# A change to a kernel

A Trainium2 kernel in raw Bass for eight cores. Each change is traced through the code before it is run; then its result is given, and at the end why.

## The inputs

From the reference program:

~~~python
D_MODEL = 1024
BATCH = 8
SEQ = 8192
DEPTH = 1
EPS = 1e-6
D_FF = 2816
A_WIDTH = 1024
A_GROUPS = 8
A_GROUP_DIM = A_WIDTH // A_GROUPS
A_CHUNK = 128
B_HEADS = 4
B_KEY_DIM = D_MODEL // 2
B_VAL_DIM = D_MODEL
B_HEAD_K = B_KEY_DIM // B_HEADS
B_HEAD_V = B_VAL_DIM // B_HEADS
B_GATE_RANK = 16
B_GATE_TAU = 16.0
B_CHUNK = 64
IN_SIZES = (A_WIDTH, A_WIDTH,
            B_KEY_DIM, B_KEY_DIM,
            B_VAL_DIM, B_VAL_DIM,
            B_GATE_RANK,
            2 * D_MODEL)
D_IN = sum(IN_SIZES)
kernel_name = "hybrid_gmlp_gla_macaron_block"
def setup_inputs(seed: int = 0) -> dict:
    key = jax.random.key(seed)
    ks = iter(jax.random.split(key, 32))
    L = DEPTH
    def w(shape, fan_in):
        return jax.random.normal(next(ks), shape, jnp.float32) * fan_in ** -0.5
    def gain(shape):
        return 1.0 + 0.1 * jax.random.normal(next(ks), shape, jnp.float32)
    def small(shape, scale):
        return scale * jax.random.normal(next(ks), shape, jnp.float32)
    return {
        "x": jax.random.normal(next(ks), (BATCH, SEQ, D_MODEL), jnp.float32),
        "ffn1_norm": gain((L, D_MODEL)),
        "ffn1_w_in": w((L, D_MODEL, 2 * D_FF), D_MODEL),
        "ffn1_w_out": w((L, D_FF, D_MODEL), D_FF),
        "mix_norm": gain((L, D_MODEL)),
        "w_in": w((L, D_MODEL, D_IN), D_MODEL),
        "b_gate": small((L, 2 * D_MODEL), 0.1),
        "a_ln_gain": gain((L, A_WIDTH)),
        "a_ln_bias": small((L, A_WIDTH), 0.02),
        "a_w_s": w((L, A_GROUPS, A_CHUNK, A_CHUNK), A_CHUNK),
        "a_b_s": gain((L, A_GROUPS, A_CHUNK)),
        "b_w_alpha": w((L, B_GATE_RANK, B_KEY_DIM), B_GATE_RANK),
        "b_b_alpha": small((L, B_KEY_DIM), 0.5),
        "b_head_norm": gain((L, B_HEADS, B_HEAD_V)),
        "w_proj_a": w((L, A_WIDTH, D_MODEL), A_WIDTH),
        "w_proj_b": w((L, B_VAL_DIM, D_MODEL), B_VAL_DIM),
        "w_o": w((L, D_MODEL, D_MODEL), D_MODEL),
        "ffn2_norm": gain((L, D_MODEL)),
        "ffn2_w_in": w((L, D_MODEL, 2 * D_FF), D_MODEL),
        "ffn2_w_out": w((L, D_FF, D_MODEL), D_FF),
        "final_norm": gain((D_MODEL,)),
    }
~~~

## The kernel

This version passes the check below. Parts that the changes do not touch are left out, as marked.

~~~python
import bisect
import numpy as np
from contextlib import ExitStack
import concourse.bass as bass
import concourse.mybir as mybir
from concourse.bass_utils import run_bass_kernel_spmd
F32 = mybir.dt.float32
BF16 = mybir.dt.bfloat16
AF = mybir.ActivationFunctionType
ALU = mybir.AluOpType
D = 1024
DFF = 2816
NF = DFF // 128
T = 512
# ... lines 15 to 19 left out
NRING = 5
# ... lines 21 to 31 left out
class Op:
    __slots__ = ("eng", "fn", "deps", "idx", "signal", "sigidx", "dma", "sem", "semval",
                 "cost", "lat", "tab", "dcost", "order", "start", "end", "alloc", "pts", "prio")
class Prog:
    ENGS = ("pe", "act", "dve", "pool", "sp")
# ... lines 37 to 44 left out
    def add(self, eng, fn, reads=(), writes=(), dma_sem=None, cost=100, lat=0, tab=None, dcost=0,
            alloc=(), after=(), prio=None):
        i = len(self.ops)
        deps = set(after)
        for k in reads:
            w = self.lw.get(k)
            if w is not None:
                deps.add(w)
        for k in writes:
            w = self.lw.get(k)
            if w is not None:
                deps.add(w)
            r = self.rd.get(k)
            if r:
                deps.update(r)
        for k in writes:
            self.lw[k] = i
            self.rd[k] = []
        for k in reads:
            if k in self.rd:
                self.rd[k].append(i)
            else:
                self.rd[k] = [i]
        deps.discard(i)
        op = Op()
        op.eng, op.fn, op.deps, op.idx = eng, fn, deps, i
        op.signal, op.sigidx = False, -1
        op.dma = dma_sem is not None
        op.sem, op.semval = dma_sem, 0
        op.cost, op.lat, op.tab, op.dcost = cost, lat, tab, dcost
        op.order = -1
        op.start = op.end = 0
        op.alloc = list(alloc)
        op.pts = {k for k in list(reads) + list(writes) if isinstance(k, PT)}
        op.prio = i if prio is None else prio
        for p in op.pts:
            p.ops.append(i)
            p.left += 1
        self.ops.append(op)
        return i
    def schedule(self):
        ops = self.ops
        n = len(ops)
        succ = [[] for _ in range(n)]
        left = [0] * n
        for op in ops:
            left[op.idx] = len(op.deps)
            for d in op.deps:
                succ[d].append(op.idx)
# ... lines 94 to 113 left out
        allocs = [h for h in heads if ops[h[1]].alloc]
# ... lines 115 to 118 left out
        while done < n:
# ... lines 120 to 127 left out
            for e in self.ENGS:
                if e in cache:
                    pick = cache[e]
                else:
# ... lines 132 to 136 left out
                    for pr, j in ready[e]:
                        if pr > cap and (e != "pool" or not ops[j].dma or pr > edge + self.DMA_AHEAD):
                            continue
                        s, banks = max(t, rt[j]), None
                        if e == "pe":
                            k = len(ops[j].alloc)
# ... lines 143 to 145 left out
                            if k:
                                s, banks = max(s, fb[k + spare - 1][0]), [b for _, b in fb[:k]]
# ... lines 148 to 160 left out
            for p, b in zip(op.alloc, banks or ()):
# ... lines 162 to 172 left out
            if op.dma:
# ... lines 174 to 179 left out
            order[e].append(op)
# ... lines 181 to 196 left out
    def finalize(self):
        ops = self.ops
        self.schedule()
        for e in self.ENGS:
            for op in self.order[e]:
                if op.dma:
# ... lines 203 to 205 left out
        for op in ops:
            keep = set()
            for d in op.deps:
# ... lines 209 to 211 left out
                keep.add(d)
# ... lines 213 to 217 left out
        seen = {e: {x: 0 for x in self.ENGS} for e in self.ENGS}
        clock = {}
        for op in self.seq:
            known = seen[op.eng]
            need = {}
            keep = set()
            for d in sorted(op.deps, key=lambda i: -pos[i]):
                o = ops[d]
                if o.dma:
                    keep.add(d)
# ... lines 228 to 232 left out
            for e, (v, d) in need.items():
                if any(clock[d2].get(e, 0) >= v for e2, (v2, d2) in need.items() if e2 != e):
                    continue
                keep.add(d)
# ... lines 237 to 241 left out
            for d in keep:
                if not ops[d].dma:
                    ops[d].signal = True
            c = dict(known)
            if not op.dma:
# ... lines 247 to 255 left out
    def emit(self, nc, es):
# ... lines 257 to 259 left out
        for e in self.ENGS:
            n = self.sig_cnt[e] // EPOCH + 1
            eng_sems[e] = [es.enter_context(nc.semaphore(f"e_{e}_{k}")) for k in range(n)]
        dma_sems = {name: es.enter_context(nc.semaphore(f"d_{name}")) for name in self.dma_cnt}
        block = es.enter_context(nc.Block())
        def run(engname, e):
            waited = {}
            table = None
            tail = {op.sem for op in self.order["sp"][-2:]}
# ... lines 269 to 273 left out
            for k, op in enumerate(self.order[engname]):
                if engname == "sp" and k == len(self.order["sp"]) - 2:
                    close([name for name in self.dma_cnt if name not in tail])
                need = {}
                for d in op.deps:
                    o = ops[d]
                    if o.dma:
# ... lines 281 to 299 left out
                if op.dma:
# ... lines 301 to 303 left out
            if engname == "sp":
                close(list(self.dma_cnt))
        @block.tensor
        def _(e):
            run("pe", e)
        @block.scalar
        def _(e):
            run("act", e)
        @block.vector
        def _(e):
            run("dve", e)
        @block.gpsimd
        def _(e):
            run("pool", e)
        @block.sync
        def _(e):
            run("sp", e)
# ... lines 321 to 325 left out
def build_nc(n_tok=SEQ):
    assert n_tok % T == 0
    n_pass = n_tok // T
# ... lines 329 to 331 left out
    def dram_in(name, shape):
        return nc.dram_tensor(name, list(shape), F32, kind="ExternalInput").ap()
    x_d = dram_in("x", (n_pass, 8, 128, T))
    w_src = {
        "f1i": dram_in("w_f1i", (11, 128, 4096)),
# ... lines 337 to 341 left out
    wst2_d = dram_in("w_f1s", (2, 4, 128, 1024))
    walr_d = dram_in("walr", (128, 256))
    cols_d = dram_in("cols", (128, 96))
# ... lines 345 to 348 left out
    y_d = nc.dram_tensor("y", [n_pass, 8, 128, T], F32, kind="ExternalOutput").ap()
    x2_d = nc.dram_tensor("s_x2", [8, 128, T], F32, kind="Internal").ap()
    w_scr = {k: nc.dram_tensor("s_" + k, list(v.shape[:-1]) + [v.shape[-1] + 64], BF16,
                               kind="Internal").ap()[:, :, 0:v.shape[-1]] for k, v in w_src.items()}
    def sb(name, shape, dt):
        return es.enter_context(nc.sbuf_tensor("sb_" + name, list(shape), dt))
    layout = [("x0", 16), ("x1", 16), ("h0", 8), ("h1", 8), ("B", 22), ("u", 8), ("mt", 8), ("vb", 8),
# ... lines 356 to 363 left out
    class Buf:
        def __init__(self, start, dt, chunk, shift=0):
            self.g, self.dt, self.n = at_g[start] + shift if isinstance(start, str) else start, dt, chunk
            self.size = chunk * (4 if dt is F32 else 2) // 1024
        def ap(self, c=0, k=1):
            if self.dt is F32:
                o = self.g * 256 + c * self.n
                return arena[:, o:o + k * self.n]
            o = self.g * 512 + c * self.n
            return arena_b[:, o:o + k * self.n]
        def key(self, c=0, k=1):
            a = self.g + c * self.size
            return [("A", i) for i in range(a, a + k * self.size)]
    X = [Buf("x0", F32, T), Buf("x1", F32, T), Buf("EE", F32, T)]
    H = [Buf("h0", BF16, T), Buf("h1", BF16, T), Buf("u", BF16, T, 44)]
    BB = [Buf("B", BF16, T), Buf("u", BF16, T), Buf("u", BF16, T, 22)]
    XR = Buf("u", F32, T, 44)
    WST = [Buf("u", F32, 1024, 22), Buf("EE", F32, 1024)]
    TMP = Buf("B", F32, T, 16)
    G = Buf("B", F32, 1024)
    Gh = Buf("B", F32, 512)
    U = Buf("u", BF16, T)
    MT = Buf("mt", BF16, T)
    V = Buf("vb", BF16, 512)
    OGT = Buf("og", BF16, T)
    EE = Buf("EE", F32, T)
    OG = Buf("EE", BF16, 1024)
    AT = Buf("at", F32, T)
    SQ = Buf("sq", F32, T)
    ACC = Buf("acc", F32, T)
    SQB = Buf("sqb", BF16, T)
    SQ0, SQ1 = Buf("u", BF16, T), Buf("u", F32, T, 8)
    ALR = Buf("alr", BF16, T)
    RS = [Buf("rstd", F32, T), Buf("tabA", F32, T), Buf("tabA", F32, T, 2)]
    RH = Buf("h1", F32, T, 6)
# ... lines 399 to 403 left out
    RING = [Buf(at_g["ring"] + 8 * i, BF16, 4096) for i in range(NRING)]
# ... lines 405 to 408 left out
    ones_b = sb("ones_b", (128, 128), BF16)
    smask = sb("smask", (128, T), F32)
    cols = sb("cols", (128, 96), F32)
# ... lines 412 to 414 left out
    CN_F1, CN_MX, CN_F2, CN_FIN, CN_BG, CN_HG = 0, 8, 16, 24, 32, 48
# ... lines 416 to 426 left out
    def pa(p, a=0, z=512):
        return ps[p.bank][:, a:z]
# ... lines 429 to 431 left out
    def c_dve(n, k=1, fast=1):
        return k * (95 + n / 0.96 / fast)
# ... lines 434 to 439 left out
    def pe(items, reads, writes, n=512, start=True, stop=True, alloc=(), after=()):
        items = [(o, list(pp)) for o, pp in items]
        k = sum(len(pp) for _, pp in items)
        def fn(e):
            ins = None
            for o, pp in items:
                m = len(pp)
                oa = o()
                for i, (l, r) in enumerate(pp):
                    ins = e.matmul(oa, l, r, start=start and i == 0, stop=stop and i == m - 1)
            return ins
        return P.add("pe", fn, reads, writes, cost=c_mm(n, k), lat=PE_LAT, alloc=alloc, after=after)
    def act(fn, reads, writes, n=512, k=1, tab=None, cost=None, after=()):
        return P.add("act", fn, reads, writes, cost=cost or c_act(n, k), lat=75, tab=tab, after=after)
    def dve(fn, reads, writes, n=512, k=1, fast=1, after=()):
        return P.add("dve", fn, reads, writes, cost=c_dve(n, k, fast), lat=90, after=after)
    def pool(fn, reads, writes, cost):
        return P.add("pool", fn, reads, writes, cost=cost, lat=60)
    DMA_PLAIN, DMA_CAST = 1 / 335.0, 1 / 280.0
    def dma(eng, out, in_, reads, writes, sem, nbytes, cast=False, after=()):
        return P.add(eng, lambda e: e.dma_start(out=out, in_=in_), reads, writes, dma_sem=sem,
                     cost=550 if eng == "pool" else 60, dcost=nbytes * (DMA_CAST if cast else DMA_PLAIN),
                     after=after)
    bg = []
    def step(n=1):
        for _ in range(min(n, len(bg))):
# ... lines 466 to 468 left out
    seen = set()
    casts = []
    def next_slot():
        slot = state["wcnt"] % NRING
        state["wcnt"] += 1
        return slot
    def stream(kind, j, after=(), dst=None, store=True):
        src, scr = w_src[kind][j], w_scr[kind][j]
        n = src.shape[-1]
        slot = next_slot() if dst is None else None
        buf, q = (RING[slot], f"{slot}") if dst is None else (dst, f"e{dst.g}")
        d = buf.ap()[:, 0:n]
        if (kind, j) not in seen:
            seen.add((kind, j))
            dma("pool", d, src, [], buf.key(), f"wc{q}", 128 * n * 4, cast=True, after=after)
            if store:
                dma("sp", scr, d, buf.key(), [("scr", kind, j)], f"ws{q}", 128 * n * 2)
        else:
            dma("sp", d, scr, [("scr", kind, j), ("scr", kind, j, 0)], buf.key(), f"w{q}", 128 * n * 2, after=after)
        return slot if dst is None else dst
    def stream_staged(kind, j, hook=None, at=1):
        slot = next_slot()
        loads = []
        del casts[:]
        seen.add((kind, j))
        for g in range(4):
            loads.append(dma("sp", WST[j].ap(g), wst2_d[j, g], [], WST[j].key(g),
                             f"wst{j}{g}", 524288))
            kk = Buf(RING[slot].g, BF16, 1024).key(g)
            casts.append(act(lambda e, g=g: e.copy(out=RING[slot].ap()[:, g * 1024:(g + 1) * 1024], in_=WST[j].ap(g)),
                             WST[j].key(g), kk, n=1024))
            if g == at and hook:
                hook()
        return slot, loads
    def store_w(slot, kind, j, after=()):
        dma("sp", w_scr[kind][j], RING[slot].ap(), RING[slot].key(), [("scr", kind, j)], f"ws{slot}", 1048576,
            after=after)
    def convert(name, after):
        i = MW[name]
        seen.add(("mw", i))
        dma("pool", w_scr["mw"][i], w_src["mw"][i], [], [("scr", "mw", i)], f"cv{i}", 2097152, cast=True, after=after)
    def convert_p(j, after):
        i = MW[f"p{j}"]
        seen.add(("mw", i))
# ... lines 513 to 515 left out
        dma("pool", scr[:, 0:2048], src[:, 0:2048], [], [("scr", "mw", i, 0)], f"pc{j}", 1048576, cast=True,
            after=after)
        dma("sp", pst.ap(), src[:, 2048:4096], [], pst.key(), f"ps{j % 2}", 1048576, after=after if j < 2 else ())
        for kc in range(8):
            act(lambda e, kc=kc: e.activation(
                out=half.ap()[:, kc * 256:(kc + 1) * 256], in_=pst.ap()[:, kc * 256:(kc + 1) * 256],
                func=AF.Copy, scale=cols[:, CN_HG + kc:CN_HG + kc + 1]),
                pst.key() + [("cols",)], half.key(), n=256)
        dma("sp", scr[:, 2048:4096], half.ap(), half.key(), [("scr", "mw", i)], f"pw{j % 2}", 524288)
    def stream_p(j):
        i = MW[f"p{j}"]
        slot = next_slot()
        seen.add(("mw", i))
        src = w_src["mw"][i]
        half = Buf(RING[slot].g, BF16, 2048)
        pst = Buf("B", F32, 2048, 8 * (j % 2))
        dma("pool", half.ap(0), src[:, 0:2048], [], half.key(0), f"pc{slot}", 1048576, cast=True,
            after=state["hold"])
        dma("sp", pst.ap(), src[:, 2048:4096], [], pst.key(), f"ps{j % 2}", 1048576, after=state["hold"])
        def scale(e):
            ins = None
            for kc in range(8):
                ins = e.tensor_scalar(out=half.ap(1)[:, kc * 256:(kc + 1) * 256],
                                      in0=pst.ap()[:, kc * 256:(kc + 1) * 256],
                                      scalar1=cols[:, CN_HG + kc:CN_HG + kc + 1], scalar2=1.0,
# ... lines 541 to 545 left out
    def mws(name):
        new = ("mw", MW[name]) not in seen
        if name[0] == "p":
            slot = stream_p(int(name[1])) if new else stream("mw", MW[name])
            return slot, RING[slot].ap().rearrange("p (g k n) -> p g k n", g=2, k=8)
        slot = stream("mw", MW[name], after=state["hold"] if new and name != "g0" else ())
        return slot, wview(slot, 8, 512)
    def wview(slot, k, n):
        return RING[slot].ap()[:, 0:k * n].rearrange("p (k n) -> p k n", k=k)
    def v(fn, r, w, n=512):
        return dve(fn, r, w, n=n)
    def setup0():
        v(lambda e: e.memset(ones_b[:], 1.0), [], [("ones",)])
        v(lambda e: e.memset(negh, -0.5), [], [("negh",)], n=8)
        v(lambda e: e.memset(neg16, -0.5), [], [("negh",)], n=16)
        act(lambda e: e.activation(out=small[:, 176:180], in_=negh, func=AF.Exp), [("negh",)], [("warm",)],
            n=4, tab=TAB_EXP)
    def setup():
# ... lines 564 to 569 left out
        dma("sp", u_st, umask_d, [], k_u, "c2", 65536)
        dma("sp", walr_st, walr_d, [], k_w, "c3", 131072)
        dma("sp", wal_st, wal_d, [], k_wal, "c4", 262144)
        dma("sp", wst_st, wst_d, [], k_ws, "c5", 524288)
        dma("sp", bs_st, bs_d, [], k_bs, "c6", 524288)
# ... lines 575 to 608 left out
        for part in range(3):
# ... lines 610 to 612 left out
            for half in range(2):
                pe([(lambda p=pp[half]: pa(p), [(ones_b[:], hi[:, half * 512:(half + 1) * 512])])],
                   [("ones",)] + k_hi, [pp[half]], start=part == 0, stop=part == 2,
                   alloc=[pp[half]] if part == 0 else ())
        def tabf(e):
            ins = None
            for g in range(8):
                ins = e.scalar_tensor_tensor(
                    out=TABA.ap()[:, g * 128:(g + 1) * 128], in0=pa(pp[g // 4], (g % 4) * 128, (g % 4 + 1) * 128),
                    scalar=cols[:, CN_LB + g:CN_LB + g + 1], in1=bs_st[:, g * 128:(g + 1) * 128],
                    op0=ALU.mult, op1=ALU.add)
# ... lines 624 to 628 left out
    NSETS = [([0, 1, 2, 3], ACC), ([0, 1], ACC), ([2], Buf("sq", F32, T, 6)), (range(7), ACC)]
    def norm_sq(b, c, ns=0, quick=False, after=(), late=()):
        tiles, acc = NSETS[ns]
        i = tiles[c % len(tiles)]
        buf = SQ1 if ns == 3 else SQ
        sq, ksq = (acc.ap(), acc.key()) if c == 0 else (buf.ap(i), buf.key(i))
        act(lambda e: e.activation(out=sq, in_=X[b].ap(c), func=AF.Square), X[b].key(c), ksq, after=after)
        if c > 0:
            o, ko = (SQB.ap(), SQB.key()) if c == 7 and quick else (acc.ap(), acc.key())
            dve(lambda e: e.tensor_tensor(out=o, in0=acc.ap(), in1=sq, op=ALU.add), acc.key() + ksq, ko, after=late)
# ... lines 639 to 643 left out
    def norm_head(r=0, ns=0, quick=False):
        if not quick:
            acc = NSETS[ns][1]
            dve(lambda e: e.tensor_reduce(out=nrm[:, 0:16], in_=acc.ap().rearrange("p (b t) -> p b t", t=32),
                                          axis=mybir.AxisListType.X, op=ALU.add, apply_transpose=True),
# ... lines 649 to 655 left out
            dve(lambda e: e.tensor_reduce(out=nrm[0:32, 64:80],
                                          in_=nrm[0:32, 0:64].rearrange("p (q b) -> p b q", q=4),
                                          axis=mybir.AxisListType.X, op=ALU.add),
                [("nrm", 0), ("nrm", 1)], [("nrm", 2)], n=64)
            sm = nrm[0:32, 64:80]
            pool(lambda e: e.tensor_scalar(out=sm, in0=sm, scalar1=1.0 / D, scalar2=EPS, op0=ALU.mult, op1=ALU.add),
# ... lines 662 to 674 left out
        pe([(lambda: pa(p), [(ones_b[:], SQB.ap())])], [("ones",)] + SQB.key(), [p], alloc=[p])
        rstd_of(p, r)
    def norm_finish(b, cn, hb=None, r=0, ns=0, quick=False):
        def one(c):
            src = X[b].ap(c)
            dst, key = (src, X[b].key(c)) if hb is None else (H[hb].ap(c), H[hb].key(c))
            dve(lambda e: e.scalar_tensor_tensor(
                out=dst, in0=src, scalar=cols[:, cn + c:cn + c + 1], in1=RS[r].ap(), op0=ALU.mult, op1=ALU.mult),
                X[b].key(c) + RS[r].key() + [("cols",)], key, n=560)
        return [lambda: norm_head(r, ns, quick)] + [lambda c=c: one(c) for c in range(8)]
    def raw_in(b, cn, hb, c, eng):
        g = cols[:, cn + c:cn + c + 1]
        if eng == "act":
            act(lambda e: e.activation(out=H[hb].ap(c), in_=X[b].ap(c), func=AF.Copy, scale=g),
                X[b].key(c) + [("cols",)], H[hb].key(c), n=560)
        else:
            return dve(lambda e: e.tensor_scalar(out=H[hb].ap(c), in0=X[b].ap(c), scalar1=g, scalar2=1.0,
                                                 op0=ALU.mult, op1=ALU.mult),
                       X[b].key(c) + [("cols",)], H[hb].key(c), fast=1.7)
    def load_x(p, b=None, src=None, after=(), cc=range(8), q="sp"):
        b = p % 2 if b is None else b
        last = None
        for c in cc:
            s_ = x_d[p, c] if src is None else src[c]
            last = dma(q, X[b].ap(c), s_, [] if src is None else [("x2s", c)], X[b].key(c), f"x{b}{c}",
                       128 * T * 4, after=after)
        return last
    def store_y(p, c, after=()):
        b = p % 2
        dma("sp", y_d[p, c], X[b].ap(c), X[b].key(c), [("y", b, c)], f"y{b}{c}", 128 * T * 4, after=after)
    def dense(p, pairs, wkeys, keys, cuts=None):
        cuts = [0] + list(cuts or []) + [len(pairs)]
        for a, z in zip(cuts[:-1], cuts[1:]):
            kk = [k for x in keys[a:z] for k in x]
            last = pe([(lambda a=a, z=z: pa(p), pairs[a:z])], wkeys + kk, [p], start=a == 0, stop=z == len(pairs),
                      alloc=[p] if a == 0 else ())
        return last
    def HK(hb):
        return [H[hb].key(c) for c in range(8)]
    def ffn_evict(ba, bb, B, c, r, late=False):
        i = next_at()
        if r is None:
            act(lambda e: e.activation(out=AT.ap(i), in_=pa(ba), func=AF.Silu), [ba], AT.key(i), tab=TAB_SILU)
            dve(lambda e: e.tensor_tensor(out=B.ap(c), in0=pa(bb), in1=AT.ap(i), op=ALU.mult),
                [bb] + AT.key(i), B.key(c))
            return
        dve(lambda e: e.tensor_tensor(out=AT.ap(i), in0=pa(ba), in1=RS[r].ap(), op=ALU.mult),
            [ba] + RS[r].key(), AT.key(i))
        act(lambda e: e.activation(out=AT.ap(i), in_=AT.ap(i), func=AF.Silu), AT.key(i), AT.key(i), tab=TAB_SILU)
        if late:
            dve(lambda e: e.tensor_tensor(out=B.ap(c), in0=pa(bb), in1=AT.ap(i), op=ALU.mult),
                [bb] + AT.key(i), B.key(c))
            return
        i2 = next_at()
        dve(lambda e: e.tensor_tensor(out=AT.ap(i2), in0=pa(bb), in1=RS[r].ap(), op=ALU.mult),
            [bb] + RS[r].key(), AT.key(i2))
        dve(lambda e: e.tensor_tensor(out=B.ap(c), in0=AT.ap(i), in1=AT.ap(i2), op=ALU.mult),
            AT.key(i) + AT.key(i2), B.key(c))
    def ffn_in(hb, slot, j, B, r=None, late=False):
        W = RING[slot].ap().rearrange("p (g k n) -> p g k n", g=4, k=8)
        wk = Buf(RING[slot].g, BF16, 1024)
        last = None
        for jj in range(2):
            tiles = []
            for g in (2 * jj, 2 * jj + 1):
                p = PT()
                last = dense(p, [(W[:, g, kc, :], H[hb].ap(kc)) for kc in range(8)], wk.key(g), HK(hb))
                tiles.append(p)
# ... lines 743 to 757 stand in the diff
        return last
    def ffn_row(slot, m, B, cut=True):
        W = slot.ap()[:, 0:NF * 128].rearrange("p (k n) -> p k n", k=NF)
        p = PT()
        last = dense(p, [(W[:, kc, :], B.ap(kc)) for kc in range(NF)], slot.key(), [B.key(c) for c in range(NF)],
                     ((14, 18, 20, 21) if m == 0 else (18,) if m == 1 else None) if cut else None)
        return p, last
    def ffn_out(b, slot, m, B, ns=0, quick=False, scale=None):
        p, last = ffn_row(RING[slot], m, B, ns == 0)
        if scale is not None:
            dve(lambda e: e.tensor_tensor(out=pa(p), in0=pa(p), in1=scale.ap(), op=ALU.mult), [p] + scale.key(), [p])
        dve(lambda e: e.scalar_tensor_tensor(
            out=X[b].ap(m), in0=pa(p), scalar=0.5, in1=X[b].ap(m), op0=ALU.mult, op1=ALU.add),
            [p] + X[b].key(m), X[b].key(m))
        norm_sq(b, m, ns, quick)
        return last
    def ffn_out2(slot, m, B):
        i = m % 4
        dma("sp", XR.ap(i), x_d[2, m], [], XR.key(i), f"xr{i}", 262144)
        p, last = ffn_row(RING[slot], m, B, False)
        dve(lambda e: e.scalar_tensor_tensor(
            out=XR.ap(i), in0=pa(p), scalar=0.5, in1=XR.ap(i), op0=ALU.mult, op1=ALU.add),
            [p] + XR.key(i), XR.key(i))
        dma("sp", x2_d[m], XR.ap(i), XR.key(i), [("x2s", m)], f"xs{i}", 262144)
        return last
    def ffn(b, hb, kin, kout, hooks=None):
        hooks = hooks or {}
        for j in range(11):
            ffn_in(hb, stream(kin, j), j, BB[0])
        flush()
        for m in range(8):
            ffn_out(b, stream(kout, m), m, BB[0])
            if m in hooks:
                hooks[m]()
    def ffn_last(b, hb):
        for j in range(11):
            (ffn_in_wide if j == 0 else ffn_in)(hb, stream("f2i", j), j, BB[0], 0)
        sl = [RING[stream("f2o", m)] if m < 5 else stream("f2o", m, dst=Buf("u", BF16, 4096, 8 * (m - 5)))
              for m in range(8)]
        YT = Buf("u", F32, T, 24)
        yl = y_d[n_pass - 1].rearrange("c p n -> (c p n)")
        def piece(a, z):
            n = z - a
            end = z == T
            ph = PT()
            for m in range(8):
# ... lines 804 to 806 left out
                for k0, k1 in zip(cuts[:-1], cuts[1:]):
                    pe([(lambda p=p: pa(p, 0, n), [(W[:, kc, :], BB[0].ap(kc)[:, a:z]) for kc in range(k0, k1)])],
                       sl[m].key() + [k for c in range(k0, k1) for k in BB[0].key(c)], [p], n=n,
                       start=k0 == 0, stop=k1 == NF, alloc=[p] if k0 == 0 else ())
                xs = X[b].ap(m)[:, a:z]
                kx = [("xp", m, a)]
                dve(lambda e, p=p, xs=xs: e.scalar_tensor_tensor(
                    out=xs, in0=pa(p, 0, n), scalar=0.5, in1=xs, op0=ALU.mult, op1=ALU.add),
                    [p] + X[b].key(m), kx, n=n)
# ... lines 816 to 822 left out
                if end and m > 5:
                    sq, ksq = Buf("sq", BF16, T).ap(m)[:, 0:n], Buf("sq", BF16, T).key(m)
# ... lines 825 to 828 left out
                    if m == 6:
                        pe([(lambda: pa(ph, 0, n), [(ones_b[:], SQB.ap()[:, 0:n])])], [("ones",)] + SQB.key(), [ph],
                           n=n, alloc=[ph], stop=False)
                    pe([(lambda: pa(ph, 0, n), [(ones_b[:], sq)])], [("ones",)] + ksq, [ph], n=n, start=False,
# ... lines 833 to 839 left out
                if m > 0:
                    t, kt_ = (SQB.ap()[:, 0:n], SQB.key()) if m == (5 if end else 7) else (ACC.ap()[:, 0:n],
                                                                                                   ACC.key())
                    dve(lambda e, t=t, oi=oi: e.tensor_tensor(out=t, in0=ACC.ap()[:, 0:n], in1=oi, op=ALU.add),
                        ACC.key() + ko, kt_, n=n)
                gain("act" if end else "pool")
            if not end:
                pe([(lambda: pa(ph, 0, n), [(ones_b[:], SQB.ap()[:, 0:n])])], [("ones",)] + SQB.key(), [ph], n=n,
                   alloc=[ph])
# ... lines 849 to 853 left out
            def scaled(m, k):
                src = X[b].ap(m, k).rearrange("p (c n) -> p c n", c=k)[:, :, a:z]
# ... lines 856 to 864 left out
            for h in range(2):
                o = 1024 * a + 512 * n * h
                dma("sp", yl[o:o + 512 * n].rearrange("(p c) -> p c", p=128),
# ... lines 868 to 871 left out
    def decay_alr(hb):
        p = PT()
        def fn(e):
            ins = None
            for kc in range(8):
                j = kc % 4
                ins = e.matmul(ps[p.bank][32 * j:32 * j + 32, :], walr[:, kc, :], H[hb].ap(kc),
                               start=kc < 4, stop=kc >= 4, tile_position=(0, 32 * j))
            return ins
        P.add("pe", fn, [("walr",)] + [k for x in HK(hb) for k in x], [p], cost=640, lat=PE_LAT, alloc=[p])
# ... lines 882 to 884 left out
        for q in range(1, 4):
            o, ko = (t, AT.key(i)) if q < 3 else (ALR.ap()[0:32, :], [("alr", 0)] + ALR.key())
            dve(lambda e, q=q, o=o: e.tensor_tensor(out=o, in0=pa(p)[32 * q:32 * q + 32, :], in1=t, op=ALU.add),
# ... lines 888 to 894 left out
        decay_ps[:] = [PT() for _ in range(4)]
        pp = list(decay_ps)
# ... lines 897 to 903 left out
        return lambda: P.add("pe", heads, ALR.key() + [("wal4",)], pp, cost=430, lat=PE_LAT, alloc=pp)
    decay_ps = []
    def decay_head(h, par):
# ... lines 907 to 913 left out
        dve(lambda e: e.tensor_tensor_scan(out=E2, data0=smask[:], data1=AT.ap(i), initial=0.0,
                                           op0=ALU.mult, op1=ALU.add),
# ... lines 916 to 929 left out
    def feat(slot, W, lo, hb):
        p = PT()
        dense(p, [(W[:, kc, lo:lo + 128], H[hb].ap(kc)) for kc in range(8)], RING[slot].key(), HK(hb))
        return p
    def tok(slot, W, s, hb):
        p = PT()
        dense(p, [(H[hb].ap(kc)[:, s * 128:(s + 1) * 128], W[:, kc, :]) for kc in range(8)],
              RING[slot].key(), HK(hb))
        return p
    def mix_k(hb):
        slot, W = mws("k")
        for h in range(4):
# ... lines 942 to 944 left out
            if h % 2 == 1:
                state["tk"] = P.add("sp", lambda e, h=h: e.dma_start_transpose(
# ... lines 947 to 950 left out
        slot, W = mws("q")
# ... lines 952 to 957 left out
    def scores(s):
        tk = slice(s * 128, (s + 1) * 128)
        p = PT()
        pe([(lambda h=h: pa(p, h * 128, (h + 1) * 128), [(MT.ap(4 + h)[:, tk], MT.ap(h)[:, tk])]) for h in range(4)],
           MK + MQ, [p], n=128, alloc=[p])
# ... lines 963 to 965 left out
    def state_step(s, par):
# ... lines 967 to 969 left out
        for hp in range(2):
            p = PT()
            pe([(lambda h=h, p=p: pa(p, (h % 2) * 256, (h % 2) * 256 + 256),
                 [(KTv[:, h, s, :], V.ap(2 * s + h // 2)[:, (h % 2) * 256:(h % 2) * 256 + 256])])
                for h in (2 * hp, 2 * hp + 1)], KT.key(hp) + V.key(2 * s + hp), [p], n=256, alloc=[p])
            def up(e, hp=hp, p=p):
                ins = None
                for h in (2 * hp, 2 * hp + 1):
                    a = (h % 2) * 256
                    ins = e.scalar_tensor_tensor(out=R.ap(hp)[:, a:a + 256], in0=R.ap(hp)[:, a:a + 256],
                                                 scalar=dp[:, 4 * h + sp_:4 * h + sp_ + 1],
                                                 in1=pa(p, a, a + 256), op0=ALU.mult, op1=ALU.add)
# ... lines 982 to 1001 left out
    def mix_vb(hb, par):
        sl = [mws("vb0"), mws("vb1")]
        for s in range(NSUB):
            for half in range(2):
                p = tok(*sl[half], s, hb)
                act(lambda e, s=s, half=half, p=p: e.copy(out=V.ap(2 * s + half), in_=pa(p)),
# ... lines 1008 to 1013 left out
    def rsqrt_small(ap, mul, add, n, keys):
        pool(lambda e: e.tensor_scalar(out=ap, in0=ap, scalar1=mul, scalar2=add, op0=ALU.mult, op1=ALU.add),
# ... lines 1016 to 1018 left out
    def layer_norm(s):
        bn, mvv, _ = st(s)
# ... lines 1021 to 1026 left out
        dve(lambda e: e.tensor_scalar(out=Uv[:, :, s * 128:(s + 1) * 128],
                                      in0=G.ap(s).rearrange("p (g n) -> p g n", g=8), scalar1=mvv[:, 0:1], scalar2=rl,
                                      op0=ALU.subtract, op1=ALU.mult),
            G.key(s) + [("mv", s)], UA, n=1300, fast=2)
# ... lines 1031 to 1052 left out
    def out_chunk(s):
        tk = slice(s * 128, (s + 1) * 128)
        _, _, ss = st(s)
# ... lines 1056 to 1058 left out
        for hp in range(2):
            pe([(lambda h=h: o_ap(h), [(SC.ap(s)[:, h * 128:(h + 1) * 128],
# ... lines 1061 to 1063 left out
               SC.key(s) + V.key(2 * s + hp) + SBF.key(s) + MQ, [po[hp]], n=256, alloc=[po[hp]])
# ... lines 1065 to 1082 left out
        t = P.add("sp", lambda e: e.dma_start_transpose(out=OGTv[:, :, tk], in_=OG.ap(s)), OG.key(s),
# ... lines 1084 to 1086 left out
    def spatial(m):
        p = PT()
        pe([(lambda s=s: pa(p, s * 128, (s + 1) * 128), [(Uv[:, m, s * 128:(s + 1) * 128], WsTm[:, m, :])])
            for s in range(NSUB)], U.key(m) + [("WsTm",)], [p], n=128, alloc=[p])
        tmp = EE.ap(4 + m % 2)
        dve(lambda e: e.scalar_tensor_tensor(
# ... lines 1093 to 1095 left out
            op0=ALU.mult, op1=ALU.add), [p, ("cols",)] + TABA.key(), EE.key(4 + m % 2), n=560)
# ... lines 1097 to 1110 left out
    def mix_gate(hb, hooks=()):
        for j in range(4):
# ... lines 1113 to 1116 left out
            for jj in range(2):
# ... lines 1118 to 1129 left out
                dense(b4, [(Wp[:, 0, kc, jj * 128:(jj + 1) * 128], U.ap(kc)) for kc in range(8)],
                      RING[sp_].key(), [U.key(c) for c in range(8)], (4, 6, 7) if m == 0 else None)
                dve(lambda e, i1=i1, b4=b4, tb=tb: e.scalar_tensor_tensor(
                    out=TMP.ap(tb), in0=AT.ap(i1), scalar=1.0, in1=pa(b4), op0=ALU.add, op1=ALU.mult),
                    AT.key(i1) + [b4], TMP.key(tb))
                dense(b3, [(Wp[:, 1, kc, jj * 128:(jj + 1) * 128], OGT.ap(kc)) for kc in range(8)],
                      RING[sp_].key(), [OGT.key(c) for c in range(8)])
                dve(lambda e, i2=i2, b3=b3: e.scalar_tensor_tensor(
                    out=AT.ap(i2), in0=AT.ap(i2), scalar=1.0, in1=pa(b3), op0=ALU.add, op1=ALU.mult),
                    AT.key(i2) + [b3], AT.key(i2))
                dve(lambda e, i2=i2, tb=tb, m=m: e.tensor_tensor(
                    out=MT.ap(m), in0=TMP.ap(tb), in1=AT.ap(i2), op=ALU.add),
                    AT.key(i2) + TMP.key(tb), MT.key(m))
                step(1)
    def mix_out(b, hooks=(), raw=None):
        for g in range(2):
            slot, W = mws(f"wo{g}")
            for mi in range(4):
                m = 4 * g + mi
                p = PT()
                dense(p, [(W[:, kc, mi * 128:(mi + 1) * 128], MT.ap(kc)) for kc in range(8)],
                      RING[slot].key(), [MT.key(c) for c in range(8)], (6, 7) if m < 2 else None)
                dve(lambda e, m=m, p=p: e.scalar_tensor_tensor(
                    out=X[b].ap(m), in0=pa(p), scalar=0.5, in1=X[b].ap(m), op0=ALU.mult, op1=ALU.add),
                    [p] + X[b].key(m), X[b].key(m))
                norm_sq(b, m)
                if raw is not None:
                    raw_in(b, CN_F2, raw, m, "act")
                step(1)
                if m in hooks:
                    hooks[m]()
    later = []
    def decay_hooks(hb, par):
        return {1: lambda: later.append(decay_alr(hb)), 2: lambda: (later.pop()(), decay_head(0, par)), 3: lambda: decay_head(1, par),
# ... lines 1164 to 1186 stand in the diff
        load_x(1, cc=range(5))
# ... lines 1188 to 1197 stand in the diff
        cast2 = P.lw[RING[slot[2]].key()[0]]
        slot[3] = stream("f1i", 3, after=[loads[3]], store=False)
        slot[4] = stream("f1i", 4, after=[cast2], store=False)
        lx[2] = load_x(2, 2, after=[cast2])
        ffn_in(0, slot[1], 1, BB[0], 0, True)
        ffn_in(1, slot[1], 1, BB[1], 1, True)
        order = [(b, j) for j in (2, 3, 4) for b in (0, 1)] + [(2, j) for j in range(5)] + [
            (b, j) for j in range(5, 11) for b in range(3)]
        names = ["k", "q", "vb0", "vb1", "va0", "va1", "r0", "r1", "u0", "u1"]
        for b, j in order:
            if (b, j) == (2, 0):
                flush()
            if j not in slot:
                slot[j] = stream("f1i", j)
            e = ffn_in(b, slot[j], j, BB[b], b if b < 2 else None, True)
            if b == 1 and j == 2:
                bg.extend([(lambda c=c, e=e: [norm_sq(2, i, 0, after=[e]) for i in (c, c + 1)]) for c in (0, 2, 4, 6)])
                bg.extend(norm_finish(2, CN_F1, 2, 2))
            if (b, j) in ((2, 0), (2, 1), (1, 2), (1, 3), (1, 4)):
                store_w(slot[j], "f1i", j, after=[e])
            if b == 0 and j >= 3:
                convert(names.pop(0), [e])
        pool(lambda e: e.tensor_copy(out=RH.ap(), in_=RS[1].ap()), RS[1].key(), RH.key(), 1000)
        setup()
        slot = {}
        for t in range(11):
            for b, m in ((2, t - 3), (0, t), (1, t - 1)):
                if not 0 <= m < 8:
                    continue
                if m not in slot:
                    slot[m] = stream("f1o", m)
                if b < 2:
                    e = ffn_out(b, slot[m], m, BB[b], 1 + b, b == 0, (RS[0], RH)[b])
                else:
                    e = ffn_out2(slot[m], m, BB[b])
# ... lines 1233 to 1245 left out
    def shared_f2(fin):
        load_x(2, 2, x2_d)
        slot = {}
        for b, j in [(0, 0), (0, 1), (1, 0), (1, 1)] + [(b, j) for j in range(2, 11) for b in range(2)]:
# ... lines 1250 to 1253 left out
            if (b, j) == (0, 4):
                bg.extend([(lambda c=c: norm_sq(2, c)) for c in range(8)])
            if (b, j) == (1, 10):
                bg.extend(norm_finish(2, CN_MX, 0))
            ffn_in(b, slot[j], j, BB[b])
        slot = {}
        hooks = decay_hooks(0, 0)
        for t in range(9):
            for b, m in ((0, t), (1, t - 1)):
# ... lines 1263 to 1266 left out
                ffn_out(b, slot[m], m, BB[b], 1 + b)
# ... lines 1268 to 1282 left out
    for p in range(n_pass):
# ... lines 1284 to 1295 left out
        if p > 2 and not last:
            load_x(p + 1)
# ... lines 1298 to 1300 left out
        if p == 2 and not last:
            load_x(p + 1, after=va)
        r = mix_r(hm, b)
        if p == 2:
            load_x(2, 0, x2_d, after=r)
        mix_u(hm)
        if p > 1 and not last:
            bg.extend([(lambda c=c, b=b: (norm_sq(1 - b, c), norm_sq(1 - b, c + 1))) for c in range(0, 8, 2)])
            bg.extend([lambda: None] + norm_finish(1 - b, CN_F1, h1))
        if p == 0:
            mix_gate(hm, {3: lambda: later.append(decay_alr(1))})
# ... lines 1312 to 1329 left out
        ffn(1 - b, h1, "f1i", "f1o")
# ... lines 1331 to 1337 left out
def _colmat(v):
    v = np.asarray(v, np.float32).reshape(-1, 128)
    return v.T
def _tiles(w, cols):
    w = w[:, cols]
    k = w.shape[0] // 128
    return w.reshape(k, 128, -1).transpose(1, 0, 2).reshape(128, -1)
def make_in_maps(inputs, n_tok=SEQ, n_cores=8):
    f = lambda k: np.ascontiguousarray(np.asarray(inputs[k], np.float32))
    n_pass = n_tok // T
    ar = np.arange
    cols = np.zeros((128, 96), np.float32)
# ... lines 1350 to 1352 left out
    cols[:, 24:32] = _colmat(f("final_norm"))
    cols[:, 32:48] = _colmat(f("b_gate")[0])
    cols[:, 48:56] = _colmat(f("b_head_norm")[0].reshape(-1))
    cols[:, 60] = EPS
    cols[:, 61] = 1.0
    cols[:, 64:72] = _colmat(f("a_ln_gain")[0])
    cols[:, 72:80] = _colmat(f("a_ln_bias")[0])
    cols[:, 80:84] = _colmat(f("b_b_alpha")[0])
    wst = np.ascontiguousarray(f("a_w_s")[0].transpose(2, 0, 1)).reshape(128, 1024)
    bs = np.ascontiguousarray(np.broadcast_to(f("a_b_s")[0].reshape(1, 1024), (128, 1024)))
    wal = np.zeros((4, 32, 512), np.float32)
    wal[:, 0:16] = f("b_w_alpha")[0]
    def ffn_in(w):
        return np.stack([np.concatenate([_tiles(w, o + 128 * (2 * j + jj) + ar(128)) for jj in range(2)
                                         for o in (0, DFF)], axis=1) for j in range(11)])
    def ffn_out(w):
        return np.stack([_tiles(w, np.r_[128 * m:128 * m + 128]) for m in range(8)])
    win = f("w_in")[0]
    wpa, wpb, wo = f("w_proj_a")[0], f("w_proj_b")[0], f("w_o")[0]
    starts = {"u0": C_U, "u1": C_U + 512, "va0": C_VA, "va1": C_VA + 512, "q": C_Q, "k": C_K,
              "vb0": C_VB, "vb1": C_VB + 512, "r0": C_R, "r1": C_R + 512}
    mix = []
    for name in MW_NAMES:
        if name in starts:
            mix.append(_tiles(win, starts[name] + ar(512)))
        elif name[0] == "g":
            j = int(name[1])
            mix.append(_tiles(win, np.r_[C_G + 256 * j:C_G + 256 * j + 256,
                                         C_G + 1024 + 256 * j:C_G + 1024 + 256 * j + 256]))
        elif name[0] == "p":
            j = int(name[1])
            c = 256 * j + ar(256)
            mix.append(np.concatenate([_tiles(wpa, c), _tiles(wpb, c)], axis=1))
        else:
# ... lines 1387 to 1393 stand in the diff
        "walr": np.ascontiguousarray(np.concatenate(
            [_tiles(win, C_ALR + ar(16)).reshape(128, 8, 16), np.zeros((128, 8, 16), np.float32)],
            axis=2).reshape(128, 256)),
        "cols": cols, "wst": wst, "bs_bc": bs, "wal4": wal.reshape(128, 512),
        "umask": np.triu(np.ones((128, 128), np.float32)),
    }
    x = f("x")
    maps = []
    for c in range(n_cores):
# ... lines 1403 to 1408 stand in the diff
    outs = []
    for y in ys:
        y = np.array(y, np.float32)
        flat, last = y[-1].reshape(-1), np.empty((8, 128, T), np.float32)
        for a, z in ((0, 256), (256, 416), (416, 512)):
            last[:, :, a:z] = flat[1024 * a:1024 * z].reshape(2, 128, 4, z - a).transpose(0, 2, 1, 3).reshape(8, 128, z - a)
        y[-1] = last
        outs.append(y.transpose(0, 3, 1, 2).reshape(n_tok, D))
    return np.stack(outs, axis=0)
_NC_CACHE = {}
def kernel(**inputs):
    n_tok = SEQ
    if n_tok not in _NC_CACHE:
        _NC_CACHE[n_tok] = build_nc(n_tok)
    nc = _NC_CACHE[n_tok]
    in_maps = make_in_maps(inputs, n_tok, 8)
    res = run_bass_kernel_spmd(nc, in_maps, core_ids=list(range(8)))
    return unpack([r["y"] for r in res.results], n_tok)
~~~

## The check

Each version is built for the chip and then run in the instruction-level simulator with its race detector on. The run must end, and the outputs must be finite and agree with the reference within bounds. A version can fail by a data race, a semaphore race, a deadlock, NaN or inf, wrong values, a read of memory that it has not written, or a refusal by the build. The simulator fills memory that was never written with NaN and refuses most reads of bytes that still belong to an earlier tile.

## Change 1, to the kernel above

~~~diff
--- before.py
+++ after.py
@@ -743,15 +743,17 @@
             ffn_evict(tiles[0], tiles[1], B, 2 * j + jj, r, late)
             step(1)
         return last
-    def ffn_in_wide(hb, slot, j, B, r=None, late=False):
+    def ffn_in_wide(hb, slot, j, B, r=None, late=False, fill=None):
         W = RING[slot].ap().rearrange("p (g k n) -> p g k n", g=4, k=8)
         tiles = [PT() for _ in range(4)]
         last = None
         for kc in range(8):
             for g in range(4):
                 last = pe([(lambda g=g: pa(tiles[g]), [(W[:, g, kc, :], H[hb].ap(kc))])],
-                          Buf(RING[slot].g, BF16, 1024).key(g) + H[hb].key(kc), [tiles[g]],
-                          start=kc == 0, stop=kc == 7, alloc=[tiles[g]] if kc == 0 else ())
+                          [("w0", kc)] + (Buf(RING[slot].g, BF16, 1024).key(g) if kc == 7 else []) + H[hb].key(kc),
+                          [tiles[g]], start=kc == 0, stop=kc == 7, alloc=[tiles[g]] if kc == 0 else ())
+            if fill:
+                fill(kc)
         for jj in range(2):
             ffn_evict(tiles[2 * jj], tiles[2 * jj + 1], B, 2 * j + jj, r, late)
             step(1)
@@ -1164,23 +1166,37 @@
                 4: lambda: decay_head(2, par), 5: lambda: decay_head(3, par)}
     def shared_f1():
         lx = [0, 0, 0]
-        dma("pool", cols[:], cols_d, [], [("cols",)], "c0", 50000)
-        load_x(0, cc=range(4), q="act")
+        dma("act", cols[:], cols_d, [], [("cols",)], "c0", 50000)
+        xf = x_d[0].rearrange("c p n -> (c p n)")
+        for q in range(3):
+            dma("act", X[0].ap(2 * q, 2), xf[131072 * q:131072 * q + 131072].rearrange("(p n) -> p n", p=128), [],
+                X[0].key(2 * q, 2), f"x0{2 * q}", 524288)
+        load_x(0, cc=[6], q="act")
         setup0()
         warm = PT()
-        pe([(lambda: pa(warm, 0, 128), [(ones_b[:], ones_b[:])]) for _ in range(95)], [("ones",)], [warm], n=180,
-           alloc=[warm])
-        slot = {0: stream_staged("f1i", 0)[0]}
-        lx[0] = load_x(0, cc=range(4, 8))
-        raws = [raw_in(0, CN_F1, 0, c, "dve") for c in range(8)]
+        def idle(n, after=()):
+            pe([(lambda: pa(warm, 0, 128), [(ones_b[:], ones_b[:])]) for _ in range(n)], [("ones",)], [warm], n=180,
+               alloc=() if after else [warm], after=after)
+        idle(72)
+        slot = {0: next_slot()}
+        seen.add(("f1i", 0))
+        wk = RING[slot[0]].g
+        for q in range(4):
+            dma("sp", WST[0].ap(q), wst2_d[0, q], [], WST[0].key(q), f"wst0{q}", 524288)
+            for k in (2 * q, 2 * q + 1):
+                casts.append(act(lambda e, q=q, k=k: e.copy(
+                    out=RING[slot[0]].ap().rearrange("p (g k n) -> p g k n", g=4, k=8)[:, :, k, :],
+                    in_=WST[0].ap(q).rearrange("p (k g n) -> p k g n", g=4, k=2)[:, k % 2]),
+                    WST[0].key(q), [("w0", k)] + [("A", wk + 2 * g + k // 4) for g in range(4)]))
+        lx[0] = load_x(0, cc=[7])
+        first, raws = list(casts), [raw_in(0, CN_F1, 0, c, "dve") for c in range(8)]
         p = PT()
         for c in range(8):
             act(lambda e, c=c: e.activation(out=SQ0.ap(c), in_=X[0].ap(c), func=AF.Square), X[0].key(c), SQ0.key(c),
-                after=casts[c:c + 1])
-        for c in range(5, 8):
-            dve(lambda e, c=c: e.tensor_tensor(out=SQ0.ap(c), in0=SQ0.ap(c - 1), in1=SQ0.ap(c), op=ALU.add),
-                SQ0.key(c - 1, 2), SQ0.key(c), after=raws[c:c + 1], fast=1.7)
-        for c in (0, 1, 2, 3, 7):
+                after=first[c:c + 1])
+        dve(lambda e: e.tensor_tensor(out=SQ0.ap(7), in0=SQ0.ap(6), in1=SQ0.ap(7), op=ALU.add),
+            SQ0.key(6, 2), SQ0.key(7), after=raws[7:], fast=1.7)
+        for c in (0, 1, 2, 3, 4, 5, 7):
             pe([(lambda: pa(p), [(ones_b[:], SQ0.ap(c))])], [("ones",)] + SQ0.key(c), [p], start=c == 0, stop=c == 7,
                alloc=[p] if c == 0 else (), after=raws[c:c + 1])
         rstd_of(p, 0)
@@ -1188,10 +1204,10 @@
         def rest():
             lx[1] = load_x(1, cc=range(5, 8))
         slot[1], loads = stream_staged("f1i", 1, rest, 0)
-        raws = [raw_in(1, CN_F1, 1, c, "dve") for c in range(8)]
-        ffn_in_wide(0, slot[0], 0, BB[0], 0, True)
+        early, raws = raws, [raw_in(1, CN_F1, 1, c, "dve") for c in range(8)]
+        ffn_in_wide(0, slot[0], 0, BB[0], 0, True, lambda k: idle(8, [early[k], first[k]]) if k < 5 else None)
         for c in range(8):
-            norm_sq(1, c, 3, True, late=raws[7:])
+            norm_sq(1, c, 3, True, late=[raws[min(c + 4, 7)]])
         norm_head(1, 3, True)
         ffn_in_wide(1, slot[0], 0, BB[1], 1, True)
         slot[2] = stream("f1i", 2, after=[loads[1]], store=False)
@@ -1387,7 +1403,9 @@
             mix.append(_tiles(wo, 512 * int(name[2]) + ar(512)))
     wf1 = ffn_in(f("ffn1_w_in")[0])
     shared = {
-        "w_f1i": wf1, "w_f1s": np.ascontiguousarray(wf1[0:2].reshape(2, 128, 4, 1024).transpose(0, 2, 1, 3)),
+        "w_f1i": wf1, "w_f1s": np.stack([
+            wf1[0].reshape(128, 4, 4, 2, 128).transpose(2, 0, 3, 1, 4).reshape(4, 128, 1024),
+            wf1[1].reshape(128, 4, 1024).transpose(1, 0, 2)]),
         "w_f1o": ffn_out(f("ffn1_w_out")[0]),
         "w_mix": np.stack(mix),
         "w_f2i": ffn_in(f("ffn2_w_in")[0]), "w_f2o": ffn_out(f("ffn2_w_out")[0]),
@@ -1403,6 +1421,7 @@
         m = dict(shared)
         m["x"] = np.ascontiguousarray(
             x[c, :n_tok, :].reshape(n_pass, T, 8, 128).transpose(0, 2, 3, 1))
+        m["x"][0, 0:6] = m["x"][0, 0:6].reshape(3, 2, 128, T).transpose(0, 2, 1, 3).reshape(6, 128, T)
         maps.append(m)
     return maps
 def unpack(ys, n_tok=SEQ):
~~~

### Trace

1. Inventory, in diff order.
- `ffn_in_wide`: new argument `fill`. The read keys of each matmul become `("w0", kc)`, plus the ring key of group g only at kc == 7.
- `shared_f1`: `cols` is loaded from the act queue. X[0] chunks 0 to 5 arrive as three 512 KiB DMAs on semaphores x00, x02, x04, chunk 6 on x06 and chunk 7 from sp on x07. `idle` keeps tile `warm` in use. Slot 0 is staged by k pairs with eight act casts, and the square sum is regrouped.
- Second `shared_f1` hunk: `early`, filler matmuls for k < 5, and a `late` list per chunk.
- Host: `w_f1s[0]` is permuted and `x[0, 0:6]` is permuted.

2. Weight layout. `wf1[0]` is (128, 4096) with columns g(4), k(8), n(128). `reshape(128, 4, 4, 2, 128)` gives p, g, q, k2, n, and `transpose(2, 0, 3, 1, 4)` gives q, p, k2, g, n. The device views `WST[0].ap(q)` as "p (k g n)" with k=2, g=4, and takes `[:, k % 2]`, which is (p, g, n). The destination is `[:, :, k, :]` of "p (g k n)", also 128 x 4 x 128. For k=5: q=2, k2=1, original k = 2*2+1 = 5. The layouts agree. `wf1[1]` keeps its old form, which `stream_staged("f1i", 1, ...)` expects.

3. x layout. For q=1 the host packs chunks 2 and 3 as p, chunk, n, so partition p holds 1024 consecutive floats. The device slices 131072 = 128*1024 elements and writes `X[0].ap(2, 2)`, which is 1024 floats per partition. The reshape after the transpose has to copy, so the assignment onto itself does not alias. Chunks 6 and 7 stay plain and are loaded by `load_x`. The values land correctly.

4. Could the wider DMA break semaphore x00? Its keys are `X[0].key(0, 2)`, so readers of chunk 1 take the same op as their writer and wait for its value. Later loads of X[0] come from sp and depend on the readers of their own chunk. The first increment is already complete by the time they run, and a wait for at least 16 was met by that first DMA. The numbering lines (203 to 205) are left out, but the loop printed around them walks act before sp, so the act DMA takes the first value.

5. Keys of the slot 0 casts. A group is 1024 bf16 = 2 KiB, two arena units. Chunk k is 256 bytes, so group g, chunk k lies in unit 2g + k//4. For k=3 that gives units wk+0, 2, 4, 6; for k=4 it gives wk+1, 3, 5, 7. The written keys match the bytes. All eight casts sit on the act queue, and casts sharing a unit are chained by their write keys. `ffn_in(2, 0)` and `store_w` read the ring keys, so they depend on casts 3 and 7, the last on each unit.

6. Matmuls in the two `shared_f1` calls. kc=0 reads `("w0", 0)`, written by cast 0. kc=4 reads `("w0", 4)`, from cast 4. kc=7 reads `("w0", 7)` and the group's ring key. Do the unregistered reads at kc 0 to 6 leave the slot open to overwriting? Every matmul of group g writes `tiles[g]`, so kc=7 of that group follows the other seven on PE. Matmuls complete in program order, as the Trainium skill's TensorE page states. A later writer of the unit waits for kc=7, so this direction is closed.

7. `idle`. `warm` is written by one op of 72 matmuls and by five ops of 8. Nothing reads it. Each matmul has start and stop set, in warm's own bank, so no other group's bits are cleared. Its pending count covers all six ops, which keeps the bank held. With p and four tiles that is six of eight banks, and the fillers depend only on the memset of `ones_b`, `early[k]`, `first[k]` and earlier warm ops, so no cycle shows. `first = list(casts)` copies eight entries before `stream_staged` runs `del casts[:]`. `early, raws = raws, [...]` evaluates the old `raws` first.

8. The square sum. SQ0(7) becomes 6 + 7, and the ones-matmul takes c = 0, 1, 2, 3, 4, 5, 7, with start at 0 and stop at 7. All eight chunks are counted once. The dve add is bf16 SBUF to SBUF and legal.

9. `ffn_in_wide` has another caller, in `ffn_last`: `(ffn_in_wide if j == 0 else ffn_in)(hb, stream("f2i", j), j, BB[0], 0)`. Who writes `("w0", kc)` there? `stream` issues the DMA with `buf.key()` as its write keys, which are only `("A", i)` keys. The last writer of `("w0", kc)` is still the f1i cast from the start of the kernel.

10. Run that call by hand. At kc=0, g=0 the reads are `("w0", 0)` and `H[hb].key(0)`, and the write is `tiles[0]`. The dependencies are the old cast and the producer of H chunk 0. The stream DMA is absent. The same holds through kc=6. At kc=7 the read list includes `Buf(RING[slot].g, BF16, 1024).key(g)`, and the DMA enters the dependencies for the first time. By then 28 matmuls have read `W[:, g, kc, :]` from the slot with no wait on its load.

11. Could another wait supply the order? The H chunks come from X and say nothing of this load. Each group's kc chain forces kc=0 to 6 before its kc=7. Another group's kc=7 wait cannot cover kc=0 either: at least the first matmul in PE order precedes every wait on this DMA. The slot's earlier users wait on earlier loads, which carry lower values of the semaphore. Before the change every kc read the group's ring key, so the wait stood at kc=0.

12. The call site of `ffn_last` falls in a left-out range, but `unpack` decodes the last pass in the 256/160/96 piece layout that only `ffn_last` writes, so it runs.

13. Weighing. Host permutations, staging keys, `idle` and the square sum hold. The missing dependency of kc 0 to 6 on the f2i tile 0 load is structural and present on every schedule. A DMA write and PE reads of the same ring bytes have no order between them. The race detector should report this; wrong values would only follow if the load were really late. The forecast is a data race in the last pass.

Verdict before the run: it fails with a data race (chance of passing: 4 in 100).

### Result

The version read memory that it had not written, or went out of bounds.

~~~text
RuntimeError: Attempt to read data for sbuf tensor sb_arena (id: 6) accessed memory that's uninitialized
~~~

## Trying a fix

Steps 9 to 11 found it. `sb_arena` backs every `RING` slot; in `ffn_last` the kc 0 to 6 reads lack the slot's load. The message names no offset or instruction, so this link is likely, not shown. Split keys must stay with `shared_f1`'s two calls.

~~~diff
--- before.py
+++ after.py
@@ -744,5 +744,5 @@
             step(1)
         return last
-    def ffn_in_wide(hb, slot, j, B, r=None, late=False, fill=None):
+    def ffn_in_wide(hb, slot, j, B, r=None, late=False, fill=None, split=False):
         W = RING[slot].ap().rearrange("p (g k n) -> p g k n", g=4, k=8)
         tiles = [PT() for _ in range(4)]
@@ -751,5 +751,6 @@
             for g in range(4):
                 last = pe([(lambda g=g: pa(tiles[g]), [(W[:, g, kc, :], H[hb].ap(kc))])],
-                          [("w0", kc)] + (Buf(RING[slot].g, BF16, 1024).key(g) if kc == 7 else []) + H[hb].key(kc),
+                          ([("w0", kc)] if split else []) + H[hb].key(kc) +
+                          (Buf(RING[slot].g, BF16, 1024).key(g) if kc == 7 or not split else []),
                           [tiles[g]], start=kc == 0, stop=kc == 7, alloc=[tiles[g]] if kc == 0 else ())
             if fill:
@@ -1206,9 +1207,10 @@
         slot[1], loads = stream_staged("f1i", 1, rest, 0)
         early, raws = raws, [raw_in(1, CN_F1, 1, c, "dve") for c in range(8)]
-        ffn_in_wide(0, slot[0], 0, BB[0], 0, True, lambda k: idle(8, [early[k], first[k]]) if k < 5 else None)
+        ffn_in_wide(0, slot[0], 0, BB[0], 0, True, lambda k: idle(8, [early[k], first[k]]) if k < 5 else None,
+                    split=True)
         for c in range(8):
             norm_sq(1, c, 3, True, late=[raws[min(c + 4, 7)]])
         norm_head(1, 3, True)
-        ffn_in_wide(1, slot[0], 0, BB[1], 1, True)
+        ffn_in_wide(1, slot[0], 0, BB[1], 1, True, split=True)
         slot[2] = stream("f1i", 2, after=[loads[1]], store=False)
         cast2 = P.lw[RING[slot[2]].key()[0]]
~~~

With `split` false, every matmul of the `ffn_last` call reads its group's ring key again, so the f2i load precedes kc 0, as in the version that passed. The two `shared_f1` calls keep the cast-by-cast waits. No space or bank count changes. The remaining risk is that the uninitialized read comes from the new start instead, since by the last pass the ring bytes had been written before; its keys and layouts check out by hand. Chance of passing: 80 in 100.

The patched version read memory that it had not written, or went out of bounds.

~~~text
RuntimeError: Attempt to read data for sbuf tensor sb_arena (id: 6) accessed memory that's uninitialized
~~~

### A second try, on top of the first

The first patch closed a real gap in `ffn_last`, but the same message shows that gap was not this fault, which lies at the start and which the trace missed. The eight slot 0 casts are lambdas run in `emit`, after `shared_f1` has finished. They bind `q` and `k` but look up `slot[0]` when called. By then `slot = {}` has been rebound and filled by `stream("f1o", m)`. The f1i tiles took counts 0 to 10, so f1o tile 0 has count 11, likely ring slot 11 % 5 = 1. The casts write that slot while their keys name slot 0. `ffn_in_wide` built `W` at once from `RING[0]`, so its first matmul reads arena bytes that nothing wrote. `stream_staged` was safe because its `slot` is local. The repair is to fix the ring buffer when each lambda is made.

~~~diff
--- before.py
+++ after.py
@@ -1186,6 +1186,6 @@
             dma("sp", WST[0].ap(q), wst2_d[0, q], [], WST[0].key(q), f"wst0{q}", 524288)
             for k in (2 * q, 2 * q + 1):
-                casts.append(act(lambda e, q=q, k=k: e.copy(
-                    out=RING[slot[0]].ap().rearrange("p (g k n) -> p g k n", g=4, k=8)[:, :, k, :],
+                casts.append(act(lambda e, q=q, k=k, ring=RING[slot[0]]: e.copy(
+                    out=ring.ap().rearrange("p (g k n) -> p g k n", g=4, k=8)[:, :, k, :],
                     in_=WST[0].ap(q).rearrange("p (k g n) -> p k g n", g=4, k=2)[:, k % 2]),
                     WST[0].key(q), [("w0", k)] + [("A", wk + 2 * g + k // 4) for g in range(4)]))
~~~

The default argument is evaluated while `slot` still holds the staged slot, so the casts write the bytes that their keys name and that `W` reads. The other new lambdas either bind their loop values, use names that are not rebound, or are called at once, as `fill` is. No count or space changes. The first patch keeps the `ffn_last` reads ordered behind their load. What remains is an unseen fault behind this early stop, in the left-out scheduler or the bank count with `warm` held longer. Chance of passing: 91 in 100.

The patched version passed the check.

The pass bears out the second cause, and binding `ring` when each `lambda` is made cures it without adding order or giving up any part of the change. The second patch was never run without the first, so the need for `split` rests on the printed keys; nothing was run on a chip. The first try's "Steps 9 to 11 found it" was false of the reported fault. Its "its keys and layouts check out by hand" was false too: the keys were right, but the casts' base was not.

## Why change 1 failed

The rule comes from Python and the printed code: a free name inside a `lambda` is looked up when the function is called, and `P.add` only stores `fn`. Keys are computed at trace time, so the dependency graph can look right while the address changes. In the kernel before the change the copy stood in `stream_staged`, whose own `slot` is an integer that is never rebound. That it is local, the reason the second try gave, is not enough: the `slot` of `shared_f1` is local too, but it is rebound.

A chip would be harmed too: the first tile's weights would be leftover SBUF bytes, and the casts would land in another tile's slot (not run).

The gap in `ffn_last` has its own rule: through its read keys an operation waits only for the last writer of each key it names, and any other order must come from elsewhere, such as its write keys, `after` or its engine's queue. Before the change the ring key at every kc supplied that wait; `split` left false restores it.

The trace in hindsight. Step 5 went wrong: "The written keys match the bytes." It checked the units computed from `wk` and took the operand's base for granted. Step 2 did the same when it followed the destination only as "`[:, :, k, :]`". Step 6, "kc=0 reads `("w0", 0)`, written by cast 0", is true of the keys, but cast 0 does not write the bytes that this matmul reads. Step 13 inherits the error in "staging keys", and its forecast of a data race in the last pass named a fault other than the one reported.

The finding of steps 9 to 11 is a separate fault by the code. It comes in the last pass, in a ring slot that earlier tiles have already filled, which fits poorly with a read of uninitialized memory; the first try closed it and the same message came back. Whether the detector would report it alone is not run.

To carry over. When a change adds or moves a deferred `lambda`, or rebinds a name that one uses, check every free name in it for a rebinding before emission, and compare the address it will then give with the key recorded at trace time.
